# A change to a kernel

A Trainium2 kernel in raw Bass. Each change is traced through the code before it is run; then its result is given, and at the end why.

## The inputs

From the reference program:

~~~python
D_MODEL = 1024
BATCH = 1
SEQ = 2048
DEPTH = 1
DEC_BATCH = 8
DEC_SEQ = 16
PAST_LEN = 1024
CHUNK = 64
HG_HEADS = 4
HG_DK = 128
HG_DV = 128
HG_WIDTH = HG_HEADS * HG_DV
RW_HEADS = 8
RW_HEAD = 64
RW_WIDTH = RW_HEADS * RW_HEAD
MIX_WIDTH = HG_WIDTH + RW_WIDTH
HG_PROJ = 2 * HG_HEADS * HG_DK + 2 * HG_WIDTH
RW_PROJ = 3 * RW_WIDTH
IN_WIDTH = HG_PROJ + RW_PROJ
RW_DECAY_LORA = 64
RW_ICLR_LORA = 64
RW_VRES_LORA = 32
RW_GATE_LORA = 128
N_GROUPS = 4
EXPERTS_PER_GROUP = 8
N_EXPERTS = N_GROUPS * EXPERTS_PER_GROUP
TOP_K = 2
D_EXPERT = 512
MOE_BLOCK = 128
NORM_EPS = 1e-6
RW_GN_EPS = 64e-5
kernel_name = 'hybrid_hgrn2_rwkv7_hmoe_stream_step'
~~~

The reference program's inputs, by name, type and shape:

~~~text
x_prompt: float32 [1, 2048, 1024]
x_sample: float32 [8, 16, 1024]
state_hgrn: float32 [1, 8, 4, 128, 128]
state_rwkv: float32 [1, 8, 8, 64, 64]
state_shift: float32 [1, 8, 1024]
c_prompt: float32 [1, 1024]
c_sample: float32 [8, 1024]
w_ada: float32 [1, 1024, 6144]
b_ada: float32 [1, 6144]
norm_mix_w: float32 [1, 1024]
norm_ffn_w: float32 [1, 1024]
w_in: float32 [1, 1024, 3584]
w_out: float32 [1, 1024, 1024]
hg_lb_logits: float32 [1, 512]
hg_norm_w: float32 [1, 512]
rw_mu_proj: float32 [1, 1536]
rw_mu_lora: float32 [1, 3, 1024]
rw_w0: float32 [1, 512]
rw_w1: float32 [1, 1024, 64]
rw_w2: float32 [1, 64, 512]
rw_a0: float32 [1, 512]
rw_a1: float32 [1, 1024, 64]
rw_a2: float32 [1, 64, 512]
rw_g1: float32 [1, 1024, 128]
rw_g2: float32 [1, 128, 512]
rw_mu_vres: float32 [0, 1024]
rw_v0: float32 [0, 512]
rw_v1: float32 [0, 1024, 32]
rw_v2: float32 [0, 32, 512]
rw_kk: float32 [1, 512]
rw_ka: float32 [1, 512]
rw_rk: float32 [1, 8, 64]
rw_ln_w: float32 [1, 512]
rw_ln_b: float32 [1, 512]
router_g_w: float32 [1, 1024, 4]
router_g_b: float32 [1, 4]
router_e_w: float32 [1, 4, 1024, 8]
router_e_b: float32 [1, 4, 8]
w_gate: float32 [1, 32, 1024, 512]
w_up: float32 [1, 32, 1024, 512]
w_down: float32 [1, 32, 512, 1024]
final_norm_w: float32 [1024]
~~~

## The kernel

This version passes the check below. Parts that the changes do not touch are left out, as marked.

~~~python
# ... lines 1 to 3 stand in the diff
from concourse import mybir
from concourse.bass import ds
F32 = mybir.dt.float32
I32 = mybir.dt.int32
U32 = mybir.dt.uint32
ALU = mybir.AluOpType
ACT = mybir.ActivationFunctionType
AX = mybir.AxisListType
D = 1024
KD = D // 128
SEQ = 2048
NSEQ, DEC = 8, 16
T = SEQ + NSEQ * DEC
NT = T // 128
# ... lines 18 to 30 left out
PRM = {"mu_proj": 0, "w0": 12, "a0": 16, "kk": 20, "ka": 24, "rk": 28, "mu_lora": 32}
# ... lines 32 to 35 left out
N_RK, N_HK = 5, 10
# ... lines 37 to 47 left out
    return np.concatenate([x.astype(np.float32) for x in out + levels + levels_t], axis=1)
# ... lines 49 to 76 left out
def load_hk(eng, t, f, out, landed, parts=((0, N_HK),)):
# ... lines 78 to 81 left out
def project(nc, t, bonus, ends, normed, held, early):
    names = []
    with ExitStack() as ctx:
        def sb(name, shape, dt=F32):
            return ctx.enter_context(nc.sbuf_tensor("pj_" + name, shape, dt))
        sems = {}
        def ev(name):
            if name not in sems:
                sems[name] = sem_of(nc, names, "pj_" + name)
            return sems[name]
# ... lines 92 to 112 left out
        ident = held["ident"]
# ... lines 114 to 124 left out
        carry = sb("carry", [128, 3])
        stat = sb("stat", [128, 2, 4])
        one = sb("one", [128, 1])
        spare = rk[:, :, :].rearrange("p a b -> p (a b)").rearrange("p (a n) -> p a n", n=D)
# ... lines 129 to 136 left out
        AR0, AR1, BK1, V, BK0, R, U, CS, E2, A, SQ, BN = [rk[:, n, :] for n in range(12)]
# ... lines 138 to 223 left out
        def _(eng):
# ... lines 225 to 244 left out
            for name, n in (("rw_mu_proj", 12), ("rw_w0", 4), ("rw_a0", 4), ("rw_kk", 4), ("rw_ka", 4)):
                r0 = PRM[name[3:]]
                eng.dma_start(prm_rows[r0:r0 + n, :], t[name][0].rearrange("(c p) -> c p", p=128)).then_inc(ev("prm_in"), 16)
            r0 = PRM["rk"]
# ... lines 249 to 293 left out
            for n, c, g in pairs():
# ... lines 295 to 297 left out
                rows = slice(N_RK * 128 * c, N_RK * 128 * (c + 1))
# ... lines 299 to 301 left out
                for s0, s1, ws in ((0, N_LEVELS, w), (N_LEVELS, N_HK, w)) if g < NG - 1 else ((0, low, w), (low, N_LEVELS, LAST), (N_LEVELS, N_HK, w)):
                    rows = slice((N_HK * c + s0) * 128, (N_HK * c + s1) * 128)
# ... lines 304 to 322 left out
        def _(eng):
# ... lines 324 to 438 left out
            for n, c, g in pairs():
# ... lines 440 to 450 left out
                if m is not None:
                    eng.wait_ge(ev("wt_in"), 32)
                    rows = hT_cols(m)
# ... lines 454 to 481 left out
        def _(eng):
# ... lines 483 to 565 left out
            for n, c, g in pairs():
                w, k0 = width(g), token(g)
                def scaled(out, bank, mu, name):
# ... lines 569 to 629 left out
        def _(eng):
            count = 0
            vstep = ev("vector_step")
            def step(ins):
                nonlocal count
                count += 1
                ins.then_inc(vstep, 1)
# ... lines 637 to 670 left out
            def keep_h(m):
# ... lines 672 to 677 left out
                for a in range(2):
                    dst = hT_cols(m)[:, 4 * a:4 * a + 4, :].rearrange("p k (s t) -> p k s t", s=NSEQ)
                    scale, shift = [mod_T[:, :, 32 * (2 * kind + a) + 1:32 * (2 * kind + a) + 9].unsqueeze(3).to_broadcast([128, 4, NSEQ, DEC]) for kind in (1, 0)]
# ... lines 681 to 738 left out
            def keep_bonus(n, c, g):
                eng.wait_ge(ev("bonus_made"), n + 1)
                for odd in range(2):
                    tiles = [ck // 2 for ck in chunks(g) if ck % 2 == odd]
                    q0, q1 = tiles[0] - chunks(g)[0] // 2, tiles[-1] + 1 - chunks(g)[0] // 2
                    rows = slice(64 * odd, 64 * odd + 64)
# ... lines 745 to 747 left out
            for n, c, g in pairs():
# ... lines 749 to 752 left out
                def mix(j, out, bank, scaled, done):
# ... lines 754 to 760 left out
                    else:
                        to = by_stream(out[:, wp:w])
# ... lines 763 to 846 left out
def recur(nc, t, bonus, ends, normed, held, held_in, early):
    names = []
    names.extend(early.values())
    with ExitStack() as ctx:
        def sb(name, shape, dt=F32):
            return ctx.enter_context(nc.sbuf_tensor("re_" + name, shape, dt))
        sems = {}
        def ev(name):
            if name not in sems:
                sems[name] = sem_of(nc, names, "re_" + name)
            return sems[name]
# ... lines 858 to 861 left out
        rows = sb("rows", [128, 2, 512])
        ident = held["ident"][:, :]
# ... lines 864 to 879 left out
        two_s = sb("S", [128, 2, 4, 128])
# ... lines 881 to 998 left out
        def _(eng):
# ... lines 1000 to 1075 left out
            def product(f, kind, banks, h, c):
                p, o = f % 2, 128 * (h // 2)
                rows = across(c) if kind == RK_B0 else chunk(c)
# ... lines 1079 to 1243 left out
            def quarter(g):
# ... lines 1245 to 1319 left out
            for pair in range(2):
                eng.wait_ge(ev("std_values"), 2)
                for n in range(2):
                    for h in range(8):
                        o = slice(256 * n + 64 * (h // 2), 256 * n + 64 * (h // 2) + 64)
                        for g in (2 * pair, 2 * pair + 1):
                            rows = quarter(g ^ 2)
# ... lines 1327 to 1335 left out
        def _(eng):
# ... lines 1337 to 1348 left out
            def keep_tok(f, n):
# ... lines 1350 to 1352 left out
                for c in range(2):
                    rows = across(c) if n == 1 else chunk(c)
# ... lines 1355 to 1481 left out
        def _(eng):
            count = 0
            vstep = ev("vector_step")
            def step(ins):
                nonlocal count
                count += 1
                ins.then_inc(vstep, 1)
# ... lines 1489 to 1522 left out
            def mask_products(f, n):
# ... lines 1524 to 1528 left out
                for c in range(2):
                    rows = (across(c), chunk(c))[n // 2]
# ... lines 1531 to 1538 left out
            def mask_y(f, lv):
                eng.wait_ge(ev("y_made"), before(f, 5) + lv)
                for g in range(2):
                    src = P_C[:, 256 * g:256 * g + 256] if lv == 1 else (P_C, P_D)[g][:, 0:256]
                    eng.copy_predicated(every_other(Y[lv - 1], g), level_mask(C_LEVEL_T, lv).bitcast(U32).unsqueeze(1).to_broadcast([128, 4, CH]),
                                        heads(src, 4)).then_inc(ev("y_kept"), 1)
            def mask_score(f, n):
                eng.wait_ge(ev("score_made"), before(f, 7) + n + 1)
                src, out = heads(P_ST[:, 256:512], 4), att[f % 2][:, :, :]
                if n == 0:
                    eng.tensor_tensor(out, src, eye[:, :].unsqueeze(1).to_broadcast([128, 4, CH]), ALU.mult).then_inc(ev("scored"), 1)
                else:
                    eng.wait_ge(ev("scored"), before(f, 7) + n)
                    eng.copy_predicated(out, level_mask(C_LEVEL, n - 1).bitcast(U32).unsqueeze(1).to_broadcast([128, 4, CH]), src).then_inc(ev("scored"), 1)
            def keep_xtf(f):
                eng.wait_ge(ev("xtf_made"), f + 1)
                for g in range(2):
                    eng.tensor_tensor(every_other(XTF[f % 2], g), heads((P_A, P_B)[g][:, 256:512], 4),
                                      eye[:, :].unsqueeze(1).to_broadcast([128, 4, CH]), ALU.subtract).then_inc(ev("xtf_kept"), 1)
# ... lines 1558 to 1562 left out
            def o_scale(b):
# ... lines 1564 to 1567 left out
                eng.tensor_tensor(heads(mix[p][:, 0:512], 4), heads(P_O[:, :], 4), hst[:, 1, :].unsqueeze(2).to_broadcast([128, 4, 128]), ALU.mult).then_inc(ev("o_scaled"), 1)
# ... lines 1569 to 1572 left out
            def y_centre(b):
# ... lines 1574 to 1582 left out
                eng.tensor_tensor(by_parity(yc[:, :]), y8, mean.unsqueeze(3).to_broadcast([128, 2, 4, RW_N]), ALU.subtract).then_inc(ev("y_centred"), 1)
# ... lines 1584 to 1588 left out
            def y_bonus(b):
# ... lines 1590 to 1597 left out
                eng.tensor_tensor(vb[:, :], vb[:, :], rows[:, 1, :], ALU.add).then_inc(ev("bonus_ready"), 1)
# ... lines 1599 to 1678 left out
N_GROUPS, PER_GROUP = 4, 8
N_EXPERTS = N_GROUPS * PER_GROUP
TOP_K = 2
NR = N_GROUPS + N_EXPERTS
N_SMALL = 4 + N_GROUPS
D_EXPERT = 512
BLOCK = 32
# ... lines 1686 to 1692 stand in the diff
    for n in matrices:
        src = t[("w_gate", "w_up", "w_down")[n]][0, ds(e, 1)].rearrange("e (p k) n -> p (e k) n", p=128)
        eng.dma_start(gate_up[:, n, :, :] if n < 2 else down[:, :, :], src).then_inc(loaded[n], 16)
def merge(nc, t, expert, gates, wgu, wd, loaded, held, held_in, tables):
    names = []
    with ExitStack() as ctx:
        def sb(name, shape, dt=F32):
            return ctx.enter_context(nc.sbuf_tensor("merge_" + name, shape, dt))
        sems = {}
        def ev(name):
            if name not in sems:
                sems[name] = sem_of(nc, names, "merge_" + name)
            return sems[name]
        wr, wr_bias, ident, iota = [held[name] for name in ("wr", "wr_bias", "ident", "iota")]
        names.append(held_in)
        w = sb("w", [128, KD, D])
        maps = sb("maps", [128, 2, 3, D])
# ... lines 1710 to 1712 left out
        x1 = sb("x1", [128, 2, D])
        h2 = sb("h2", [128, 2, D])
# ... lines 1715 to 1722 left out
        pick = sb("pick", [128, N_GROUPS, PER_GROUP])
        es = sb("es", [128, PER_GROUP])
        ex = sb("ex", [128, 8])
        zeros = sb("zeros", [128, D])
# ... lines 1727 to 1732 left out
        def tiles(eng, body):
# ... lines 1734 to 1741 left out
        def _(eng):
            def at_tile(i, n):
                return n * 128 if i is None else i * 256 + n * 128
            def load_m(i, n):
                if n >= 2:
                    eng.wait_ge(ev("m_turned"), at(i, 2, n - 1))
                eng.dma_start(m_in[:, n % 2, :], t["mix"][ds(at_tile(i, n), 128), :]).then_inc(ev(f"m_in{n % 2}"), 16)
# ... lines 1749 to 1754 left out
            def body(i, n):
                p = n % 2
                eng.wait_ge(ev("x1_ready"), at(i, 2, n + 1))
                eng.dma_start(t["x1"][ds(at_tile(i, n), 128), :], x1[:, p, :]).then_inc(ev(f"x1_out{p}"), 16)
                if not (i is None and n + 3 > NT - 1):
                    load_m(i, n + 3)
# ... lines 1761 to 1771 stand in the diff
                            eng.dma_start(maps[DEC * s:DEC * s + DEC, 1, a, :],
                                          t["mods"][1 + s:2 + s, row * D:row * D + D].to_broadcast([DEC, D])).then_inc(ev("sample_maps_in"), 16)
                if i is None:
                    for e, matrix in {0: [(0, 0)], 1: [(0, 1)], NT - 3: [(0, 2), (1, 0)], NT - 2: [(1, 1)], NT - 1: [(1, 2)]}.get(n, []):
                        load_expert(eng, t, e, wgu[e], wd[e], loaded[e], [matrix])
            load_m(None, 0)
            load_m(None, 1)
            for half in range(2):
                for part in range(2):
                    k, c = slice(4 * part, 4 * part + 4), slice(512 * half, 512 * half + 512)
                    eng.dma_start(w[:, k, c], t["w_out"][0].rearrange("(k p) n -> p k n", p=128)[:, k, c]).then_inc(ev(f"w_in{half}{part}"), 16)
            load_x(None, 0)
            for n, row in enumerate((GATE1, SCALE2, SHIFT2)):
                eng.dma_start(maps[:, 0, n, :], t["mods"][0:1, row * D:row * D + D].to_broadcast([128, D])).then_inc(ev("maps_in"), 16)
# ... lines 1786 to 1788 left out
                eng.dma_start(tables["const"][:, n, :], t["const"][:, 128 * c:128 * c + 128]).then_inc(ev("tables_in"), 16)
            eng.dma_start(tables["iota"][:, :], t["iota"]).then_inc(ev("tables_in"), 16)
# ... lines 1791 to 1797 stand in the diff
        @block.tensor
        def _(eng):
# ... lines 1800 to 1824 left out
            def logits(i, n):
# ... lines 1826 to 1830 left out
                for k in range(KD):
                    for c in range(2):
                        tokens = slice(64 * c, 64 * c + 64)
# ... lines 1834 to 1849 left out
        def _(eng):
# ... lines 1851 to 1866 left out
            def body(i, n):
# ... lines 1868 to 1872 left out
                if n >= 2:
                    eng.wait_ge(ev(f"h2_out{n % 2}"), at(i, 16, 16 * (n // 2)))
                    eng.wait_ge(ev("h2_turned"), at(i, 2, n - 1))
                eng.activation(h2[:, n % 2, :], x1[:, n % 2, :], ACT.Square, accum_out=stat[:, 0:1]).then_inc(ev("squared"), 1)
# ... lines 1877 to 1879 left out
                eng.activation(stat[:, 3:4], stat[:, 2:3], ACT.Exp, scale=-0.5).then_inc(ev("root_ready"), 1)
# ... lines 1881 to 1889 left out
        def _(eng):
            count = 0
            vstep = ev("vector_step")
            def step(ins):
                nonlocal count
                count += 1
                ins.then_inc(vstep, 1)
# ... lines 1897 to 1903 left out
            def norm(i, n):
# ... lines 1905 to 1912 left out
                eng.tensor_tensor(x1[:, p, :], PO[:, :, :].rearrange("p a b -> p (a b)"), m[:, 0, :], ALU.mult).then_inc(ev("out_read"), 1)
                eng.wait_ge(ev("out_read"), at(i, 2, n + 1))
                eng.wait_ge(ev(f"x_in{p}"), at(i, 16, 16 * (n // 2 + 1)))
                eng.tensor_tensor(x1[:, p, :], x1[:, p, :], x[:, p, :], ALU.add).then_inc(ev("x1_ready"), 1)
                eng.wait_ge(ev("squared"), at(i, 2, n + 1))
                eng.tensor_scalar(stat[:, 1:2], stat[:, 0:1], 1.0 / D, NORM_EPS, ALU.mult, ALU.add).then_inc(ev("var_ready"), 1)
# ... lines 1919 to 1921 left out
                eng.tensor_tensor(h2[:, p, :], h2[:, p, :], m[:, 2, :], ALU.add).then_inc(ev("h2_ready"), 1)
# ... lines 1923 to 1971 left out
            eng.memset(zeros[:, :], 0.0).then_inc(ev("zeros_made"), 1)
# ... lines 1973 to 1977 left out
def experts(nc, t, expert, gates, wgu, wd, loaded, tables):
    names = []
    with ExitStack() as ctx:
        def sb(name, shape, dt=F32):
            return ctx.enter_context(nc.sbuf_tensor("moe_" + name, shape, dt))
        sems = {}
        def ev(name):
            if name not in sems:
                sems[name] = sem_of(nc, names, "moe_" + name)
            return sems[name]
        NA = NT * TOP_K
        names += loaded[0] + loaded[1]
        KE = D_EXPERT // 128
# ... lines 1991 to 2000 stand in the diff
        blocks_f = sb("blocks_f", [128, 2, N_EXPERTS])
        first_f = sb("first_f", [128, N_EXPERTS])
# ... lines 2003 to 2018 stand in the diff
        sg = sb("sg", [128, 128])
        hid = sb("hid", [128, 128])
        hT = sb("hT", [128, KE, BLOCK])
        y = [sb(f"y{p}", [128, 256]) for p in range(2)]
        PTY = ctx.enter_context(nc.psum_tensor("moe_PTY", [128, 2, 512], F32))
        PG = ctx.enter_context(nc.psum_tensor("moe_PG", [128, 2, 512], F32))
        PH = ctx.enter_context(nc.psum_tensor("moe_PH", [128, 2, 512], F32))
# ... lines 2026 to 2037 stand in the diff
        PLACE_GROUPS = ((0, 9), (9, 17), (17, 26), (26, NA))
        def total(eng):
            return eng.value_load(table[0:1, N_EXPERTS // 2:N_EXPERTS // 2 + 1], min_val=MIN_BLOCKS * N_EXPERTS, max_val=MAX_BLOCKS)
        def blocks_of_pair(eng, i):
            packed = eng.value_load(table[0:1, ds(i, 1)], min_val=0, max_val=PACK * PACK * (MAX_BLOCKS + 1) - 1)
            return packed // (PACK * PACK), packed // PACK % PACK, packed % PACK
        with nc.Block() as block:
            @block.sync
            def _(eng):
                def load_pair(i):
                    before, first, second = blocks_of_pair(eng, i - 1)
                    for p in range(2):
                        done = before + first if p == 0 else before + first + second
                        eng.wait_ge(ev("gu_made"), done)
                        load_expert(eng, t, i * 2 + p, wgu[p], wd[p], loaded[p], range(2))
# ... lines 2053 to 2073 stand in the diff
                for p in range(3):
                    eng.wait_ge(ev(f"out{p}"), 16 * len(range(p, NT, 3)))
            @block.vector
            def _(eng):
                count = 0
                vstep = ev("vector_step")
                def step(ins):
                    nonlocal count
# ... lines 2082 to 2088 stand in the diff
                                       expert[:, :, :].rearrange("p a b -> p (a b)").unsqueeze(2).to_broadcast([128, NA, N_EXPERTS]), ALU.is_equal))
                step(eng.tensor_tensor(member[:, :, :], onehot[:, :, 0, :], onehot[:, :, 1, :], ALU.add))
                eng.sem_inc(ev("member_ready"), 1)
                step(eng.tensor_tensor(quarters[:, 0, :], const[:, 0, 0:BLOCK], const[:, 0, BLOCK:2 * BLOCK], ALU.add))
# ... lines 2093 to 2118 left out
                eng.sem_inc(ev("table_ready"), 1)
# ... lines 2120 to 2127 left out
                flat = dest[:, :, :].rearrange("p a b -> p (a b)")
                step(eng.tensor_scalar(block_i[:, :], flat, 5, None, ALU.logical_shift_right))
                step(eng.tensor_copy(block_f[:, :], block_i[:, :]))
                step(eng.scalar_tensor_tensor(place[:, :], block_f[:, :], -float(BLOCK), dest_f[:, :, :].rearrange("p a b -> p (a b)"),
                                              ALU.mult, ALU.add))
                for a0, a1 in PLACE_GROUPS:
                    a, n_a = slice(a0, a1), a1 - a0
# ... lines 2135 to 2159 stand in the diff
                eng.wait_ge(ev("gathered0"), 16)
                turn_x(0)
                n_pairs = total(eng) // 2
                with eng.Fori(0, n_pairs) as i:
                    for p in range(2):
                        g = i * 2 + p
                        eng.wait_ge(ev(f"gathered{1 - p}"), i * 16 + (16 + 16 * p))
                        eng.wait_ge(ev("gu_made"), g + 1)
                        turn_x(1 - p)
# ... lines 2169 to 2175 stand in the diff
                keep_y(n_pairs * 2 + 1, 1, n_pairs)
                def normalise(n):
                    eng.wait_ge(ev("final_root"), n + 1)
                    if n >= 3:
                        eng.wait_ge(ev(f"out{n % 3}"), 16 * (n // 3))
                    eng.scalar_tensor_tensor(out[n % 3], sums[n % 3], mean[:, n % 3, 2:3], maps[:, 2, :], ALU.mult, ALU.mult).then_inc(ev("final_ready"), 1)
# ... lines 2182 to 2189 stand in the diff
                    eng.tensor_tensor(a, a, maps[:, n // (NT - 1), :], ALU.mult).then_inc(ev("rows_gated"), 1)
                    if n >= 2:
                        normalise(n - 2)
                normalise(NT - 2)
                normalise(NT - 1)
            @block.scalar
# ... lines 2196 to 2206 stand in the diff
                    for p in range(2):
# ... lines 2208 to 2228 stand in the diff
                        eng.wait_ge(ev("final_ready"), n - 2)
                    eng.activation(squares, sums[n % 3], ACT.Square, accum_out=m[:, 0:1]).then_inc(ev("final_squared"), 1)
                    eng.wait_ge(ev("final_squared"), n + 1)
                    eng.activation(m[:, 1:2], m[:, 0:1], ACT.Ln, scale=1.0 / D, bias=eps[:, :]).then_inc(ev("final_log"), 1)
                    eng.wait_ge(ev("final_log"), n + 1)
                    eng.activation(m[:, 2:3], m[:, 1:2], ACT.Exp, scale=-0.5).then_inc(ev("final_root"), 1)
            @block.gpsimd
            def _(eng):
                eng.memset(eps[:, :], NORM_EPS).then_inc(ev("eps_ready"), 1)
                eng.wait_ge(ev("table_ready"), 1)
                n_blocks = total(eng)
# ... lines 2240 to 2276 stand in the diff
                by_expert = member[:, :, :].rearrange("p n e -> p e n")
                for h, experts_of in enumerate((slice(0, CUT), slice(CUT, N_EXPERTS))):
# ... lines 2279 to 2285 stand in the diff
                        ins = eng.matmul(PH[32 * q:32 * q + 32, 0, 0:MAX_BLOCKS + 1], is_place[:, n, :], is_block[:, n, :], start=(n < 4), stop=(n >= NA - 4))
# ... lines 2287 to 2292 stand in the diff
                    eng.wait_ge(ev("hid_ready"), g + 1)
                    for k in range(KD):
                        for q in range(4):
                            ins = eng.matmul(PG[32 * q:32 * q + 32, 0, 0:256].rearrange("p (a b) -> p a b", a=2), xT[:, k, :], wgu[p][:, :, k, 128 * q:128 * q + 128],
                                             start=(k == 0), stop=(k == KD - 1))
                    ins.then_inc(ev("gu_made"), 1)
                def down(g, p):
                    eng.wait_ge(ev("hT_made"), g)
                    eng.wait_ge(ev("y_kept"), g + 1)
# ... lines 2302 to 2305 left out
                    ins.then_inc(ev("y_made"), 1)
# ... lines 2307 to 2312 left out
                def next_expert(g, i, p):
                    for matrix in range(2):
                        eng.wait_ge(loaded[p][matrix], i * 16 + 16)
                    eng.sem_inc(ev("expert_begun"), 1)
# ... lines 2317 to 2319 left out
                    eng.sem_inc(ev("down_begun"), 1)
# ... lines 2321 to 2327 left out
                with eng.Fori(1, N_EXPERTS // 2) as i:
                    before, first, second = blocks_of_pair(eng, i)
                    next_expert(before, i, 0)
                    rest_of_expert(before, first, 0)
                    next_expert(before + first, i, 1)
# ... lines 2333 to 2348 stand in the diff
                        ins = eng.matmul(sums[n % 3][:, o], ident, pick[n % N_PICK][0][:, o], start=False, stop=True)
                    ins.then_inc(ev("sum_ready"), 1)
    finish(nc, names)
def program(nc, t):
    holding = ExitStack()
    shapes = {"wr": [KD, NR], "wr_bias": [NR], "ident": [128], "iota": [N_EXPERTS]}
    held = {name: holding.enter_context(nc.sbuf_tensor(f"held_{name}", [128] + shape, F32, side="right")) for name, shape in shapes.items()}
    held_in = nc.alloc_semaphore("held_in")
    early = {name: nc.alloc_semaphore(f"early_{name}") for name in ("rk0", "rk1", "hk0")}
    with nc.sbuf_tensor("bonus", [128, NT, 8], F32) as bonus, nc.sbuf_tensor("ends", [128, 2, 4, N_ENDS], F32) as ends, \
            nc.sbuf_tensor("normed", [128, KD, 1 + T], F32) as normed:
        project(nc, t, bonus, ends, normed, held, early)
        recur(nc, t, bonus, ends, normed, held, held_in, early)
    with nc.sbuf_tensor("expert", [128, NT, TOP_K], F32) as expert, nc.sbuf_tensor("gates", [128, NT, TOP_K], F32) as gates:
        with ExitStack() as ctx:
            wgu = [ctx.enter_context(nc.sbuf_tensor(f"wgu{p}", [128, 2, KD, D_EXPERT], F32)) for p in range(2)]
            wd = [ctx.enter_context(nc.sbuf_tensor(f"wd{p}", [128, D_EXPERT // 128, D], F32)) for p in range(2)]
# ... lines 2366 to 2371 left out
SCRATCH = {
    "mods": ((1 + NSEQ, ADA), F32),
    "rk": ((4 * N_RK * 128, T), F32),
    "hk": ((4 * N_HK * 128, T), F32),
# ... lines 2376 to 2383 stand in the diff
    ("new_hgrn_p", (1, 1, HG_HEADS, 128, 128)), ("new_rwkv_p", (1, 1, RW_HEADS, RW_N, RW_N)), ("shift_p", (1, 1, D)),
    ("new_hgrn_s", (1, NSEQ, HG_HEADS, 128, 128)), ("new_rwkv_s", (1, NSEQ, RW_HEADS, RW_N, RW_N)), ("shift_s", (1, NSEQ, D)),
# ... lines 2386 to 2392 left out
def shape_constants():
    tok = np.arange(128)[:, None] + 128 * np.arange(NT)[None, :]
    return {
        "const": constants(),
        "reset": resets(),
# ... lines 2398 to 2404 stand in the diff
    from concourse.bass_utils import run_bass_kernel_spmd
    nc = bacc.Bacc("TRN2", target_bir_lowering=False, num_devices=1)
    arrays, t = {}, {}
    given = {name: np.ascontiguousarray(inputs[name]) for name in INPUTS}
# ... lines 2409 to 2412 left out
    for name, (shape, dt) in SCRATCH.items():
        t[name] = nc.dram_tensor(f"scratch_{name}", shape, dt, kind="Internal").ap()
    for name, shape in OUTPUTS:
# ... lines 2416 to 2419 left out
~~~

## The check

Each version is built for the chip and then run in the instruction-level simulator with its race detector on. The run must end, and the outputs must be finite and agree with the reference within bounds. A version can fail by a data race, a semaphore race, a deadlock, NaN or inf, wrong values, a read of memory that it has not written, or a refusal by the build. The simulator fills memory that was never written with NaN and refuses most reads of bytes that still belong to an earlier tile. The race detector takes semaphore waits and drains, with what follows from them, as order. Queue order serves between TensorE's matmuls and transposes, except in the row-tile case below; on another engine it does not order a compute instruction's write after an earlier compute instruction's read, whatever the distance. It also counts as data races, when nothing orders them, two engines on one PSUM bank and 32-partition quadrant, reads included; two matmuls from different row tiles of one tiling mode into one bank and quadrant; and two Pool instructions in which different Q7 cores both read or both write the same 16 partitions, the cores being counted from each operand's start partition. A wait on an engine's compute instruction covers its earlier compute instructions. Most reads of SBUF or PSUM bytes last written under another tensor's name are refused, padding included.

## Change 1, to the kernel above

~~~diff
--- before.py
+++ after.py
@@ -1,3 +1,4 @@
+import math
 from contextlib import ExitStack
 import numpy as np
 import concourse.bass as bass
@@ -1686,7 +1687,6 @@
 MIN_BLOCKS = 2
 MAX_BLOCKS = T * TOP_K // BLOCK + MIN_BLOCKS * N_EXPERTS
 N_IOTA = 256
-N_KEPT = 12
 PACK = 128
 LOWEST = -3.0e38
 def load_expert(eng, t, e, gate_up, down, loaded, matrices=range(3)):
@@ -1761,11 +1761,10 @@
                 if not (i is None and n + 2 > NT - 1):
                     load_x(i, n + 2)
                 eng.wait_ge(ev("h2_ready"), at(i, 2, n + 1))
-                eng.dma_start(t["h2"][ds(at_tile(i, n), 128), :], h2[:, p, :]).then_inc(ev(f"h2_out{p}"), 16)
+                eng.dma_start(t["h2"][ds(at_tile(i, n) + BLOCK, 128), :], h2[:, p, :]).then_inc(ev(f"h2_out{p}"), 16)
                 if i is None and n == 0:
                     eng.wait_ge(ev("zeros_made"), 1)
-                for part in range(3):
-                    eng.dma_start(t["y_rows"][ds(at_tile(i, n) * 3 + 128 * part, 128), :], zeros[:, :]).then_inc(ev("zeros_out"), 16)
+                    eng.dma_start(t["h2"][0:BLOCK, :], zeros[0:BLOCK, :]).then_inc(ev("zeros_out"), 16)
                 if i is None and n < 2:
                     for s in range(4 * n, 4 * n + 4):
                         for a, row in enumerate((GATE1, SCALE2, SHIFT2)):
@@ -1791,7 +1790,7 @@
             eng.dma_start(tables["tokens"][:, :, :].rearrange("p a b -> p (a b)"), t["token_ids"]).then_inc(ev("tables_in"), 16)
             tiles(eng, body)
             eng.wait_ge(ev("tables_in"), 80)
-            eng.wait_ge(ev("zeros_out"), 16 * 3 * NT)
+            eng.wait_ge(ev("zeros_out"), 16)
             for p in range(2):
                 eng.wait_ge(ev(f"x1_out{p}"), 16 * ((NT + 1 - p) // 2))
                 eng.wait_ge(ev(f"h2_out{p}"), 16 * ((NT + 1 - p) // 2))
@@ -1991,10 +1990,18 @@
         const, iota, tokens = [tables[name] for name in ("const", "iota", "tokens")]
         quarters = sb("quarters", [128, 4, BLOCK])
         of_quarters = sb("of_quarters", [128, MAX_BLOCKS + 1])
-        onehot = sb("onehot", [128, NT, TOP_K, N_EXPERTS])
-        member = sb("member", [128, NT, N_EXPERTS])
+        tiles = sb("tiles", [128, 3 + NT, D])
+        used = 0
+        def part(*shape):
+            nonlocal used
+            size = math.prod(shape)
+            flat = tiles[:, :, :].rearrange("p a n -> p (a n)")[:, used:used + size]
+            used += size
+            return flat
+        onehot = part(NT, TOP_K, N_EXPERTS).rearrange("p (a b e) -> p a b e", a=NT, b=TOP_K)
+        member = part(NT, N_EXPERTS).rearrange("p (a e) -> p a e", a=NT)
         CUT = 512 // NT
-        carry = sb("carry", [128, N_EXPERTS, NT])
+        carry = part(N_EXPERTS, NT).rearrange("p (e a) -> p e a", a=NT)
         blocks_i = sb("blocks_i", [128, N_EXPERTS], I32)
         odd = sb("odd", [128, 2], I32)
         odd_f = sb("odd_f", [128, 1])
@@ -2003,16 +2010,23 @@
         table = sb("table", [128, N_EXPERTS // 2 + 1], I32)
         dest_f = sb("dest_f", [128, NT, TOP_K])
         dest = sb("dest", [128, NT, TOP_K], I32)
+        row_of = sb("row_of", [128, 2, MAX_BLOCKS + 1])
+        of_gates = sb("of_gates", [128, MAX_BLOCKS + 1])
+        gate_rows = sb("gate_rows", [128, MAX_BLOCKS + 1])
+        gate_row = sb("gate_row", [128, 2])
+        spare_row = sb("spare_row", [128, 1], I32)
         block_i = sb("block_i", [128, NA], I32)
         block_f = sb("block_f", [128, NA])
         place = sb("place", [128, NA])
-        is_place = sb("is_place", [128, NA, BLOCK])
-        is_block = sb("is_block", [128, NA, MAX_BLOCKS + 1])
-        rows = sb("rows", [128, MAX_BLOCKS + 4], I32)
-        row = sb("row", [128, 4], I32)
+        is_place = part(NA, BLOCK).rearrange("p (a b) -> p a b", b=BLOCK)
+        gate_place = part(NA, BLOCK).rearrange("p (a b) -> p a b", b=BLOCK)
+        is_block = part(NA, MAX_BLOCKS + 1).rearrange("p (a b) -> p a b", b=MAX_BLOCKS + 1)
+        rows = sb("rows", [128, MAX_BLOCKS + 4, 2], I32)
+        row = sb("row", [128, 2, 2], I32)
         share = sb("share", [128, 4])
-        x1 = sb("x1", [128, N_KEPT, D])
+        x1, maps = tiles[:, 3:3 + NT, :], tiles[:, 0:3, :]
         quarter = sb("quarter", [128, 1])
+        unused = sb("unused", [128, 1])
         restart = sb("restart", [128, N_EXPERTS, NT])
         xg = [sb(f"xg{p}", [128, 256]) for p in range(2)]
         xT = sb("xT", [128, KD, BLOCK])
@@ -2026,12 +2040,11 @@
         PY = PTY[:, 1, 0:256]
         within = PG[:, :, :].rearrange("p a b -> p (a b)")[:, 0:NT * N_EXPERTS].rearrange("p (n e) -> p n e", e=N_EXPERTS)
         ident = const[:, 0, :]
-        N_PICK = 6
-        maps = is_block[:, :, :].rearrange("p a b -> p (a b)")[:, 0:3 * D].rearrange("p (a n) -> p a n", a=3)
         spare = [wgu[p][:, a, 2 * k:2 * k + 2, :].rearrange("p k n -> p (k n)") for p in range(2) for a in range(2) for k in range(KD // 2)]
+        spare += [wd[p][:, k, :] for p in range(2) for k in range(KE)]
+        N_PICK = 10
         pick = [spare[2 * n:2 * n + 2] for n in range(N_PICK)]
         out, squares = spare[2 * N_PICK:2 * N_PICK + 3], spare[2 * N_PICK + 3]
-        xs = [x1[:, n, :] if n < N_KEPT else wd[(n - N_KEPT) // 4][:, (n - N_KEPT) % 4, :] for n in range(NT)]
         mean = sb("mean", [128, 3, 4])
         eps = sb("eps", [128, 1])
         sums = [bank[:, :, :].rearrange("p a n -> p (a n)") for bank in (PTY, PG, PH)]
@@ -2053,21 +2066,26 @@
                         eng.wait_ge(ev("y_made"), done + 1)
                         load_expert(eng, t, i * 2 + p, wgu[p], wd[p], loaded[p], range(2, 3))
                 eng.wait_ge(ev("table_ready"), 1)
-                with eng.Fori(1, 1 + N_KEPT) as i:
+                with eng.Fori(1, N_EXPERTS // 2) as i:
                     load_pair(i)
                     eng.dma_start(x1[:, ds(i - 1, 1), :].rearrange("p a n -> p (a n)"), t["x1"][ds(i * 128 - 128, 128), :]).then_inc(ev("x1_in"), 16)
-                with eng.Fori(1 + N_KEPT, N_EXPERTS // 2) as i:
-                    load_pair(i)
-                eng.wait_ge(ev("rows_made"), 1)
+                for n in range(N_EXPERTS // 2 - 1, NT):
+                    eng.dma_start(x1[:, n, :], t["x1"][128 * n:128 * n + 128, :]).then_inc(ev("x1_in"), 16)
                 eng.dma_start(maps[:, 0, :], t["mods"][0:1, GATE2 * D:GATE2 * D + D].to_broadcast([128, D])).then_inc(ev("maps_in"), 16)
                 eng.dma_start(maps[:, 2, :], t["final_norm_w"].rearrange("(o n) -> o n", o=1).to_broadcast([128, D])).then_inc(ev("maps_in"), 16)
                 for s in range(NSEQ):
                     eng.dma_start(maps[DEC * s:DEC * s + DEC, 1, :], t["mods"][1 + s:2 + s, GATE2 * D:GATE2 * D + D].to_broadcast([DEC, D])).then_inc(ev("sample_map_in"), 16)
-                eng.wait_ge(ev("x1_in"), 16 * N_KEPT)
-                eng.wait_ge(ev("y_made"), total(eng) + 1)
-                for n in range(N_KEPT, NT):
-                    eng.dma_start(xs[n], t["x1"][128 * n:128 * n + 128, :]).then_inc(ev("rest_in"), 16)
+                eng.wait_ge(ev("all_stored"), 1)
+                def load_y(n):
+                    for j in range(TOP_K):
+                        r0 = (BLOCK + T) * j + BLOCK + 128 * n
+                        eng.dma_start(pick[n % N_PICK][j], t["y"][r0:r0 + 128, :]).then_inc(ev(f"picked{n % N_PICK}"), 16)
+                for n in range(N_PICK):
+                    load_y(n)
                 for n in range(NT):
+                    if n + N_PICK < NT:
+                        eng.wait_ge(ev("sum_ready"), n + 1)
+                        load_y(n + N_PICK)
                     eng.wait_ge(ev("final_ready"), n + 1)
                     dst = t["y_prompt"][0, 128 * n:128 * n + 128, :] if n < NT - 1 else t["y_sample"].rearrange("b t d -> (b t) d")
                     eng.dma_start(dst, out[n % 3]).then_inc(ev(f"out{n % 3}"), 16)
@@ -2082,7 +2100,7 @@
                     count += 1
                     ins.then_inc(vstep, 1)
                     eng.wait_ge(vstep, count)
-                step(eng.memset(rows[:, :], 0))
+                step(eng.memset(rows[:, :, :], 0))
                 step(eng.memset(restart[:, :, :], 1.0))
                 step(eng.memset(restart[:, :, 0:1], 0.0))
                 step(eng.tensor_tensor(onehot[:, :, :, :].rearrange("p a b e -> p (a b) e"), iota[:, 0:N_EXPERTS].unsqueeze(1).to_broadcast([128, NA, N_EXPERTS]),
@@ -2135,25 +2153,42 @@
                     nb = MAX_BLOCKS + 1
                     step(eng.tensor_tensor(is_block[:, a, :], iota[:, 0:nb].unsqueeze(1).to_broadcast([128, n_a, nb]),
                                            block_f[:, a].unsqueeze(2).to_broadcast([128, n_a, nb]), ALU.is_equal))
-                    step(eng.tensor_tensor(is_place[:, a, :], iota[:, 0:BLOCK].unsqueeze(1).to_broadcast([128, n_a, BLOCK]),
+                    step(eng.tensor_tensor(gate_place[:, a, :], iota[:, 0:BLOCK].unsqueeze(1).to_broadcast([128, n_a, BLOCK]),
                                            place[:, a].unsqueeze(2).to_broadcast([128, n_a, BLOCK]), ALU.is_equal))
-                    step(eng.tensor_tensor(is_place[:, a, :], is_place[:, a, :],
+                    step(eng.tensor_tensor(is_place[:, a, :], gate_place[:, a, :],
                                            tokens[:, :, :].rearrange("p a b -> p (a b)")[:, a].unsqueeze(2).to_broadcast([128, n_a, BLOCK]), ALU.mult))
                     eng.sem_inc(ev("places_ready"), 1)
-                step(eng.tensor_scalar(dest[:, :, :], dest_f[:, :, :], float(BLOCK), None, ALU.add))
+                    step(eng.tensor_tensor(gate_place[:, a, :], gate_place[:, a, :],
+                                           gates[:, :, :].rearrange("p a b -> p (a b)")[:, a].unsqueeze(2).to_broadcast([128, n_a, BLOCK]), ALU.mult))
+                    eng.sem_inc(ev("gates_placed"), 1)
                 step(eng.tensor_tensor(quarter[:, :], const[:, 1, BLOCK - 1:BLOCK], const[:, 1, 2 * BLOCK - 1:2 * BLOCK], ALU.add))
                 step(eng.tensor_tensor(quarter[:, :], quarter[:, :], const[:, 1, 3 * BLOCK - 1:3 * BLOCK], ALU.add))
                 step(eng.tensor_scalar(quarter[:, :], quarter[:, :], -1.0, 3.0, ALU.mult, ALU.add))
+                step(eng.scalar_tensor_tensor(unused[:, :], quarter[:, :], 1.0 - 4 * BLOCK, tokens[:, 0, 0:1], ALU.mult, ALU.add))
+                step(eng.tensor_scalar(unused[:, :], unused[:, :], -4.0 * BLOCK, None, ALU.add))
+                step(eng.tensor_copy(rows[:, 2, 1:2], unused[:, :]))
+                step(eng.tensor_copy(spare_row[:, :], unused[:, :]))
+                for p in range(2):
+                    step(eng.memset(y[p][:, :], 0.0))
                 step(eng.memset(PY, 0.0))
                 eng.wait_ge(ev("quarters_made"), 1)
                 step(eng.tensor_copy(of_quarters[:, :], PH[:, 0, 0:MAX_BLOCKS + 1]))
                 eng.sem_inc(ev("quarters_kept"), 1)
                 eng.wait_ge(ev("rows_made"), 1)
-                step(eng.tensor_scalar(rows[:, 0:MAX_BLOCKS + 1], PG[:, 0, 0:MAX_BLOCKS + 1], 4.0, quarter[:, :], ALU.mult, ALU.add))
+                step(eng.tensor_scalar(row_of[:, 0, :], PG[:, 0, 0:MAX_BLOCKS + 1], quarter[:, :], unused[:, :], ALU.add, ALU.max))
+                step(eng.tensor_scalar(row_of[:, 1, :], row_of[:, 0, :], 4.0 * (BLOCK + T), -4.0 * (BLOCK + T), ALU.is_ge, ALU.mult))
+                step(eng.tensor_tensor(rows[:, 0:MAX_BLOCKS + 1, 0], row_of[:, 0, :], row_of[:, 1, :], ALU.add))
+                step(eng.tensor_copy(rows[:, 3:MAX_BLOCKS + 4, 1], row_of[:, 0, :]))
                 eng.sem_inc(ev("rows_ready"), 1)
+                eng.wait_ge(ev("gates_made"), 1)
+                step(eng.tensor_copy(of_gates[:, :], PH[:, 1, 0:MAX_BLOCKS + 1]))
+                eng.sem_inc(ev("gates_kept"), 1)
+                eng.wait_ge(ev("gates_spread"), 1)
+                step(eng.tensor_copy(gate_rows[:, :], PG[:, 1, 0:MAX_BLOCKS + 1]))
+                eng.sem_inc(ev("gate_rows_ready"), 1)
                 def keep_y(g, p, stored):
                     eng.wait_ge(ev("y_made"), g)
-                    eng.wait_ge(ev(f"y{p}_out"), stored * 64 + 64)
+                    eng.wait_ge(ev(f"y{p}_out"), stored * 16 + 16)
                     eng.tensor_copy(y[p][:, :], PY[:, :]).then_inc(ev("y_kept"), 1)
                 def turn_x(p):
                     eng.transpose(xT[:, :, :], xg[p][:, :].rearrange("p (i k) -> p k i", k=KD)).then_inc(ev("xT_made"), 1)
@@ -2169,7 +2204,8 @@
                         eng.wait_ge(ev("sigmoid_made"), g + 1)
                         eng.tensor_tensor(sg[:, :], sg[:, :], PG[:, 0, 0:128], ALU.mult).then_inc(ev("silu_made"), 1)
                         eng.wait_ge(ev("silu_made"), g + 1)
-                        eng.tensor_tensor(hid[:, :], sg[:, :], PG[:, 0, 128:256], ALU.mult).then_inc(ev("hid_ready"), 1)
+                        eng.wait_ge(ev("gate_row_ready"), g + 1)
+                        eng.scalar_tensor_tensor(hid[:, :], sg[:, :], gate_row[:, p:p + 1], PG[:, 0, 128:256], ALU.mult, ALU.mult).then_inc(ev("hid_ready"), 1)
                         keep_y(g + 1, 1 - p, i)
                         eng.wait_ge(ev("hid_ready"), g + 2)
                         eng.transpose(hT[:, :, :], hid[:, :].rearrange("p (i k) -> p k i", k=KE)).then_inc(ev("hT_made"), 1)
@@ -2182,8 +2218,8 @@
                 eng.wait_ge(ev("maps_in"), 32)
                 for n in range(NT):
                     a, b = pick[n % N_PICK]
-                    eng.wait_ge(ev("scaled"), n + 1)
-                    eng.scalar_tensor_tensor(a, b, gates[:, n, 1:2], a, ALU.mult, ALU.add).then_inc(ev("rows_summed"), 1)
+                    eng.wait_ge(ev(f"picked{n % N_PICK}"), 32 * (n // N_PICK + 1))
+                    eng.tensor_tensor(a, a, b, ALU.add).then_inc(ev("rows_summed"), 1)
                     eng.wait_ge(ev("rows_summed"), n + 1)
                     if n == NT - 1:
                         eng.wait_ge(ev("sample_map_in"), 16 * NSEQ)
@@ -2196,11 +2232,6 @@
             def _(eng):
                 eng.preload_act_table_set("sigmoid_and_others")
                 eng.wait_ge(ev("table_ready"), 1)
-                def store_y(g, p):
-                    eng.wait_ge(ev("y_kept"), g + 2)
-                    for n in range(4):
-                        eng.dma_start(t["y_rows"][ds(g * BLOCK, BLOCK), 256 * n:256 * n + 256], y[p][32 * n:32 * n + 32, :]).then_inc(ev(f"y{p}_out"), 16)
-                    eng.sem_inc(ev("store_begun"), 1)
                 n_blocks = total(eng)
                 n_pairs = n_blocks // 2
                 with eng.Fori(0, n_pairs) as i:
@@ -2208,21 +2239,9 @@
                         g = i * 2 + p
                         eng.wait_ge(ev("gu_made"), g + 1)
                         eng.activation(sg[:, :], PG[:, 0, 0:128], ACT.Sigmoid).then_inc(ev("sigmoid_made"), 1)
-                        store_y(g, 1 - p)
-                store_y(n_pairs * 2, 1)
-                eng.wait_ge(ev("y0_out"), n_pairs * 64 + 64)
-                eng.wait_ge(ev("y1_out"), n_pairs * 64 + 128)
-                eng.sem_inc(ev("all_stored"), 1)
                 eng.preload_act_table_set("natural_log_exp_and_others")
-                def scale(n):
-                    eng.wait_ge(ev(f"picked{n % N_PICK}"), 32 * (n // N_PICK + 1))
-                    a = pick[n % N_PICK][0]
-                    eng.activation(a, a, ACT.Copy, scale=gates[:, n, 0:1]).then_inc(ev("scaled"), 1)
                 eng.wait_ge(ev("eps_ready"), 1)
-                scale(0)
                 for n in range(NT):
-                    if n + 1 < NT:
-                        scale(n + 1)
                     m = mean[:, n % 3, :]
                     eng.wait_ge(ev("sum_ready"), n + 1)
                     if n >= 3:
@@ -2240,37 +2259,47 @@
                 eng.wait_ge(ev("rows_ready"), 1)
                 def gather(p):
                     eng.sem_inc(ev("gather_begun"), 1)
-                    eng.indirect_dma_start(xg[p][:, :], None, t["h2"].rearrange("t (q c) -> (t q) c", q=4), bass.IndirectOffsetOnAxis(ap=row[:, p:p + 1], axis=0)).then_inc(ev(f"gathered{p}"), 16)
+                    eng.indirect_dma_start(xg[p][:, :], None, t["h2"].rearrange("t (q c) -> (t q) c", q=4), bass.IndirectOffsetOnAxis(ap=row[:, p, 0:1], axis=0)).then_inc(ev(f"gathered{p}"), 16)
+                def scatter(p, to):
+                    eng.sem_inc(ev("scatter_begun"), 1)
+                    eng.indirect_dma_start(t["y"].rearrange("t (q c) -> (t q) c", q=4), bass.IndirectOffsetOnAxis(ap=to, axis=0), y[p][:, :], None).then_inc(ev(f"y{p}_out"), 16)
                 for p in range(2):
-                    eng.tensor_copy(row[:, p:p + 1], rows[:, p:p + 1]).then_inc(ev("row_ready"), 1)
+                    eng.tensor_copy(row[:, p, 0:1], rows[:, p, 0:1]).then_inc(ev("row_ready"), 1)
                     eng.wait_ge(ev("row_ready"), p + 1)
                     gather(p)
+                scatter(0, spare_row[:, 0:1])
+                eng.wait_ge(ev("y0_out"), 16)
+                scatter(1, spare_row[:, 0:1])
+                eng.wait_ge(ev("y1_out"), 16)
+                eng.wait_ge(ev("gate_rows_ready"), 1)
                 n_pairs = n_blocks // 2
                 with eng.Fori(0, n_pairs) as i:
                     for p in range(2):
                         eng.wait_ge(ev(f"gathered{p}"), i * 16 + 16)
-                        eng.tensor_copy(row[:, p:p + 1], rows[:, ds(i * 2 + (p + 2), 1)]).then_inc(ev("row_ready"), 1)
+                        eng.wait_ge(ev(f"y{1 - p}_out"), i * 16 + 16)
+                        eng.tensor_copy(row[:, p, :], rows[:, ds(i * 2 + (p + 2), 1), :].rearrange("p a b -> p (a b)")).then_inc(ev("row_ready"), 1)
+                        eng.wait_ge(ev("hid_ready"), i * 2 + (p + 1))
+                        eng.tensor_copy(gate_row[:, p:p + 1], gate_rows[:, ds(i * 2 + p, 1)]).then_inc(ev("gate_row_ready"), 1)
                         eng.wait_ge(ev("row_ready"), i * 2 + (p + 3))
                         eng.wait_ge(ev("xT_made"), i * 2 + (p + 1))
                         gather(p)
+                        eng.wait_ge(ev("y_kept"), i * 2 + (p + 2))
+                        scatter(1 - p, row[:, p, 1:2])
                 for p in range(2):
                     eng.wait_ge(ev(f"gathered{p}"), n_pairs * 16 + 16)
-                eng.wait_ge(ev("all_stored"), 1)
-                eng.sem_inc(ev("pick_begun"), 1)
-                for n in range(NT):
-                    if n >= N_PICK:
-                        eng.wait_ge(ev("sum_ready"), n - N_PICK + 1)
-                    for j in range(TOP_K):
-                        eng.indirect_dma_start(pick[n % N_PICK][j], None, t["y_rows"][:, :], bass.IndirectOffsetOnAxis(ap=dest[:, n, j:j + 1], axis=0)).then_inc(ev(f"picked{n % N_PICK}"), 16)
-                for p in range(N_PICK):
-                    eng.wait_ge(ev(f"picked{p}"), 32 * len(range(p, NT, N_PICK)))
+                eng.wait_ge(ev("y1_out"), n_pairs * 16 + 16)
+                eng.tensor_copy(row[:, 0, :], rows[:, ds(n_pairs * 2 + 2, 1), :].rearrange("p a b -> p (a b)")).then_inc(ev("row_ready"), 1)
+                eng.wait_ge(ev("row_ready"), n_pairs * 2 + 3)
+                eng.wait_ge(ev("y_kept"), n_pairs * 2 + 2)
+                scatter(1, row[:, 0, 1:2])
+                eng.wait_ge(ev("y0_out"), n_pairs * 16 + 16)
+                eng.wait_ge(ev("y1_out"), n_pairs * 16 + 32)
+                eng.sem_inc(ev("all_stored"), 1)
             @block.tensor
             def _(eng):
                 eng.wait_ge(ev("member_ready"), 1)
                 for name in ("hid_ready", "y_made", "y_kept"):
                     eng.sem_inc(ev(name), 1)
-                for p in range(2):
-                    eng.sem_inc(ev(f"y{p}_out"), 64)
                 flat = member[:, :, :].rearrange("p a e -> p (a e)")
                 eng.matmul(PG[:, 0, :], const[:, 1, :], flat[:, 0:512], start=True, stop=True)
                 eng.matmul(PG[:, 1, 0:32], const[:, 1, :], flat[:, 512:544], start=True, stop=True)
@@ -2279,7 +2308,16 @@
                     n = NT * (experts_of.stop - experts_of.start)
                     ins = eng.matmul(PTY[:, h, 0:n].rearrange("p (e n) -> p e n", n=NT), const[:, 2, :], by_expert[:, experts_of, :], start=True, stop=True)
                 ins.then_inc(ev("counted"), 1)
+                def gates_of(g):
+                    eng.wait_ge(ev("gates_placed"), g + 1)
+                    for n in range(*PLACE_GROUPS[g]):
+                        q = n % 4
+                        ins = eng.matmul(PH[32 * q:32 * q + 32, 1, 0:MAX_BLOCKS + 1], gate_place[:, n, :], is_block[:, n, :], start=(n < 4), stop=(n >= NA - 4))
+                    if g == len(PLACE_GROUPS) - 1:
+                        ins.then_inc(ev("gates_made"), 1)
                 for g, (a0, a1) in enumerate(PLACE_GROUPS):
+                    if g > 1:
+                        gates_of(g - 2)
                     eng.wait_ge(ev("places_ready"), g + 1)
                     for n in range(a0, a1):
                         q = n % 4
@@ -2287,6 +2325,10 @@
                 ins.then_inc(ev("quarters_made"), 1)
                 eng.wait_ge(ev("quarters_kept"), 1)
                 eng.matmul(PG[:, 0, 0:MAX_BLOCKS + 1], quarters[:, :, :].rearrange("p a b -> p (a b)"), of_quarters[:, :], start=True, stop=True).then_inc(ev("rows_made"), 1)
+                gates_of(len(PLACE_GROUPS) - 2)
+                gates_of(len(PLACE_GROUPS) - 1)
+                eng.wait_ge(ev("gates_kept"), 1)
+                eng.matmul(PG[:, 1, 0:MAX_BLOCKS + 1], quarters[:, :, :].rearrange("p a b -> p (a b)"), of_gates[:, :], start=True, stop=True).then_inc(ev("gates_spread"), 1)
                 eng.wait_ge(ev("rows_ready"), 1)
                 def gate_up(g, p):
                     eng.wait_ge(ev("xT_made"), g + 1)
@@ -2333,16 +2375,14 @@
                     rest_of_expert(before + first, second, 1)
                 n_blocks = total(eng)
                 down(n_blocks, 1)
-                eng.wait_ge(ev("all_stored"), 1)
-                eng.wait_ge(ev("x1_in"), 16 * N_KEPT)
+                eng.wait_ge(ev("y_kept"), n_blocks + 2)
+                eng.wait_ge(ev("x1_in"), 16 * NT)
                 for n in range(NT):
-                    if n == N_KEPT:
-                        eng.wait_ge(ev("rest_in"), 16 * (NT - N_KEPT))
                     if n >= 3:
                         eng.wait_ge(ev("final_ready"), n - 2)
                     for h in range(2):
                         o = slice(512 * h, 512 * h + 512)
-                        eng.matmul(sums[n % 3][:, o], ident, xs[n][:, o], start=True, stop=False)
+                        eng.matmul(sums[n % 3][:, o], ident, x1[:, n, o], start=True, stop=False)
                     eng.wait_ge(ev("rows_gated"), n + 1)
                     for h in range(2):
                         o = slice(512 * h, 512 * h + 512)
@@ -2376,8 +2416,8 @@
     "tm": ((T, 1536), F32),
     "mix": ((T, D), F32),
     "x1": ((T, D), F32),
-    "h2": ((T, D), F32),
-    "y_rows": ((3 * 128 * NT, D), F32),
+    "h2": ((BLOCK + T, D), F32),
+    "y": ((TOP_K * (BLOCK + T), D), F32),
 }
 OUTPUTS = [
     ("y_prompt", (1, SEQ, D)), ("y_sample", (NSEQ, DEC, D)),
@@ -2398,7 +2438,7 @@
         "even": np.stack([np.broadcast_to((np.arange(128) // DEC % 2 == n), (128, 128)) for n in range(2)], axis=1).reshape(128, 256).astype(np.float32),
         "even_row": np.stack([np.arange(128) // DEC % 2 == n for n in range(2)], axis=1).astype(np.float32),
         "iota": np.broadcast_to(np.arange(N_IOTA, dtype=np.float32), (128, N_IOTA)).copy(),
-        "token_ids": np.repeat(tok, TOP_K, axis=1).astype(np.float32),
+        "token_ids": (4 * (BLOCK + tok[:, :, None] + (BLOCK + T) * np.arange(TOP_K))).reshape(128, NT * TOP_K).astype(np.float32),
     }
 def kernel(**inputs):
     import concourse.bacc as bacc
~~~

### Trace

1. Hunks in order.
 - `import math` is added and `N_KEPT` removed.
 - `merge` writes h2 rows shifted by `BLOCK`, and zeros `t["h2"][0:BLOCK, :]` once. `zeros_out` falls to 16.
 - `tiles` [128, 20, 1024] holds onehot, member, carry, is_place, gate_place and is_block by `part`, and later maps (0:3) and x1 (3:20).
 - New small tensors: row_of, of_gates, gate_rows, gate_row, spare_row, unused. `rows` and `row` gain a last axis of 2.
 - `spare` gains wd slices, and N_PICK becomes 10.
 - sync loads all x1 tiles and, after `all_stored`, the picked rows by plain DMA.
 - vector builds gate_place, unused and row_of, and folds the gate into `hid`.
 - scalar loses store_y and scale.
 - gpsimd scatters y by indirect DMA.
 - tensor adds gates_of (PH bank 1) and a spread matmul (PG bank 1).
 - DRAM shapes of h2 and y, and `token_ids`, change.

2. Sizes. T = 2176, NT = 17, NA = 34, MAX_BLOCKS = 136 + 64 = 200. Parts in floats: onehot 0..1088, member ..1632, carry ..2176, is_place ..3264, gate_place ..4352, is_block ..11186. `tiles` has 20480, so they fit. The old tensors took 22386 + 208 floats; the new take about 21700. Space shrinks.

3. Does x1 or maps overwrite a part still in use? The first x1 load (columns 3072..4096) covers is_place and gate_place. It follows `load_pair(1)`, which waits `gu_made` for the blocks of the first expert. gate_up stands on TensorE after all gates_of calls and after `rows_ready`, and a wait covers earlier instructions. The vector's work on onehot, member and carry precedes `rows_ready`. Tiles 0..14 load in the loop and 15..16 after it, giving 17 increments of 16, which `wait_ge(ev("x1_in"), 16 * NT)` needs. Closed by the `gu_made` wait.

4. Row numbers. tokens = 4*(32 + tok + 2208*j). For partition p = 32q + b, `unused` = -127q + 128 + 4p - 128 = 4b + q, from 0 to 127. An occupied place gives at least 128, so `ALU.max` picks it; an empty place gives q, so `unused` wins. The test at 8832 separates j: the largest value for j = 0 is 4*2207 + 3 = 8831. Subtraction leaves the h2 row. The largest scatter index is 4*4415 + 3 = 17663, with 17664 rows in `y`. In range, and within one DMA no destination repeats.

5. Block shift. `rows[:, 3:MAX_BLOCKS + 4, 1]` puts block g at slot g+3. At trip g the copy reads slot g+2, which is block g-1, and `scatter(1 - p, ...)` sends the buffer that keep_y filled at that trip. g = 0 reads slot 2, `unused`. The last uses slot n_pairs*2+2, block n-1. Correct.

6. h2 and y contents. h2 rows 0..31 are zeroed and awaited through `zeros_out`. Pick reads rows 2208*j + 32 + 128n onward; each (token, j) is scattered once. Rows 2208..2239 are never read. No unwritten read appears.

7. PSUM. gates_of writes PH bank 1 in four column tiles with start for n < 4, while vector reads PH bank 0: different banks. The spread matmul writes PG bank 1 while the rows use bank 0; `within` was consumed before. Vector reads after `gates_made` and `gates_spread`. TensorE waits `gates_kept` before the spread. Final sums wait `y_kept` at n_blocks + 2, which lies after all loop reads of PTY and PG. Ordered.

8. Could the TensorE and vector preludes deadlock? PE: places 0, 1, gates 0, places 2, gates 1, places 3, `quarters_made`, `quarters_kept`, `rows_made`, gates 2, 3, `gates_kept`. Vector posts `places_ready` and `gates_placed` for all four groups before waiting on `quarters_made`, and each later pair alternates. No cycle.

9. Loop, g = 0: gpsimd waits gathered0 >= 16, y1_out >= 16, hid_ready >= 1 (TensorE's seed), writes gate_row[0], gathers, and waits y_kept >= 2. Vector waits gate_row_ready >= 1, then keeps y[1] after y1_out >= 16, making y_kept 2. g = 1: hid_ready >= 2, y0_out >= 16, gather, y_kept >= 3. g = 2: y1_out >= 32. Last: y_kept >= n+2 = 1 + n + 1. The gather precedes the y_kept wait, so vector's next trip is fed. No deadlock. gate_row[p] was last read by trip g-2, and hid_ready >= g+1 covers that. Each y_out semaphore has one DMA in flight, so its counts are clean.

10. Picks. spare has 16 + 8 = 24 slices; 20 + 3 + 1 are used. load_y starts after `all_stored`, behind the last down. Reuse waits `sum_ready` n+1, which follows the vector's add and TensorE's read. The hid operand set is two tensors, one in PSUM, and a [128,1] scalar: legal.

11. Now the scatters against one another in `t["y"]`. The prologue waits `y0_out` 16 and `y1_out` 16 after each spare scatter. In the loop, trip g waits `y{1 - p}_out` at i*16 + 16. Which scatter is that? For g = 2 it is y1_out >= 32, the scatter of g = 0. So the wait covers trip g-2 only. Does anything cover g-1? The scatter at g = 1 (from y[0]) waits gathered1, y0_out >= 16, hid_ready, xT_made and y_kept >= 3; the keep_y behind that waits y0_out >= 16. y1_out >= 32 is not among these. Scatters g-1 and g are therefore both in flight, on one queue. The Trainium skill's DMA page says that two DMAs through one queue are not ordered and that only the completion semaphore orders them.

12. Do two consecutive scatters share bytes? Every empty place (b, q) goes to the same spare row 4b + q, whichever block it is. Trip 0 writes all 128 spare rows. An expert with at most 32 pairs and `MIN_BLOCKS` = 2 has a wholly padded second block, adjacent to a padded first block if it has fewer than 32. An extra block to make the total even, if added after a partial block, overlaps as well; the code for `odd` is left out. A block with any empty place at trip g beside a padded block at g-1 is a write-write overlap in DRAM without order. The values are junk and unread, so outputs survive; the race does not depend on them. If the detector takes an indirect destination as the whole tensor, the overlap occurs on every trip.

13. Weighing. Ordering, counts, shapes and values otherwise hold. The one gap is consecutive scatters to the shared spare rows of `t["y"]`, unordered by any semaphore. It depends on the routing, or on how the indirect destination is tracked. The forecast is a data race in DRAM, with a pass possible if no neighbouring blocks are both padded.

Verdict before the run: it fails with a data race (chance of passing: 44 in 100).

### Result

The version passed the check. It also gave the right result on a Trainium2 chip.

## Why change 1 passed

A near version failed with a data race:

~~~text
RaceCondition: Single-core race (core 0)
WRITE(moe_row) without proper synchronization with prior op READ(moe_row) that updates moe_y1_out to 32, but this WRITE only waited on moe_y1_out >= 16 since its last clear or decrement (41 increments before that are not counted).
Prior Instruction I-20007 :  PL DMACopy out=[dt.float32@scratch_y_set:[[256, 17664], [1, 256]]] in=[dt.float32@moe_y1_set:[[256, 128], [1, 256]], dt.int32@moe_row_set+1:[[4, 128], [1, 1]], R[Pool_last_index_20005]] queue=qPoolDynamic mode=Copy oob_is_err=True cce_op=AluOpType.bypass single_packet=False ant_dge_precooked=False  update:S[moe_y1_out]+=16
[cut]
~~~

From that version to this one:

~~~diff
--- before.py
+++ after.py
@@ -2277,4 +2277,5 @@
                     for p in range(2):
                         eng.wait_ge(ev(f"gathered{p}"), i * 16 + 16)
+                        eng.wait_ge(ev(f"y{1 - p}_out"), i * 16 + 16)
                         eng.tensor_copy(row[:, p, :], rows[:, ds(i * 2 + (p + 2), 1), :].rearrange("p a b -> p (a b)")).then_inc(ev("row_ready"), 1)
                         eng.wait_ge(ev("hid_ready"), i * 2 + (p + 1))
@@ -2287,4 +2288,5 @@
                 for p in range(2):
                     eng.wait_ge(ev(f"gathered{p}"), n_pairs * 16 + 16)
+                eng.wait_ge(ev("y1_out"), n_pairs * 16 + 16)
                 eng.tensor_copy(row[:, 0, :], rows[:, ds(n_pairs * 2 + 2, 1), :].rearrange("p a b -> p (a b)")).then_inc(ev("row_ready"), 1)
                 eng.wait_ge(ev("row_ready"), n_pairs * 2 + 3)
~~~

The break that the near version shows is reuse of `row`. `scatter(1 - p, row[:, p, 1:2])` reads its offsets from `row` inside a DMA that posts `y{1 - p}_out`. Two trips later `eng.tensor_copy(row[:, p, :], ...)` overwrites them.

The line that keeps this right is `eng.wait_ge(ev(f"y{1 - p}_out"), i * 16 + 16)`. The prologue scatter brings `y1_out` to 16 and trip 0 brings it to 32. Trip 2 (i = 1, p = 0) waits for 32 before it writes. Trip 3 waits for `y0_out` 32, posted by trip 1. After the loop `n_pairs * 16 + 16` covers the last reader of `row[:, 0, :]`.

The near version lacks exactly these two waits. By trip 2, Pool's own prologue wait and, behind `y_kept`, `keep_y(1, 1, 0)` had proved only `y1_out` >= 16. Its message says just that: the WRITE waited on 16 while the READ of `moe_row` at `+1` posts 32.

The rule is in the skill's DMA page, and the message fits it: the DMA's full completion count shows that it has finished; issue order on Pool does not. The near version on a chip: not run. This version was right on a chip.

The trace in hindsight. Step 9 recited `y1_out >= 32` and closed reuse of `gate_row`, but never asked what that wait protects: the offsets in `row`. Step 11 saw that it reaches back two trips and treated this as a gap, although two trips is the reuse distance of `row[:, p, :]`.

Steps 11 and 12 are right that consecutive scatters have no semaphore between them and may share spare rows. The passing version has this overlap whenever neighbouring blocks both have the same empty place, and the detector reported nothing; no run shows whether the drawn routing brings such neighbours, or which rule would spare them. The near version's message prints a scatter's `out` as all 17664 rows of `scratch_y`, yet names no pair of scatters. The values cannot matter: spare indices 0 to 127 are rows 0 to 31 of `y`, while `r0 = (BLOCK + T) * j + BLOCK + 128 * n` starts at 32. Step 12 said so, yet step 13 forecast a race, on an unchecked guess about the routing or how the indirect destination is tracked.

To carry over. When an indirect DMA takes its offsets from a small reused tile, match each overwrite of that tile with a wait on that DMA's own completion count, reached at the reuse distance.
